# A change to a kernel

A Trainium2 kernel in raw Bass. Each change is traced through the code before it is run; then its result is given, and at the end why.

## The inputs

From the reference program:

~~~python
D_MODEL = 1024
BATCH = 1
SEQ = 512
DEPTH = 2
DEC_BATCH = 8
DEC_SEQ = 1
PAST_LEN = 4096
PAGE_SIZE = 128
N_MIXERS = 2
N_A_LAYERS = (DEPTH + 1) // 2
N_B_LAYERS = DEPTH // 2
D_CONV = D_MODEL
CONV_A_W = 3
D_RNN = D_MODEL
N_RG_BLOCKS = 8
RG_BLOCK = D_RNN // N_RG_BLOCKS
CONV_B_W = 4
RG_C = 8.0
N_GROUPS = 4
EXP_PER_GROUP = 8
N_EXPERTS = N_GROUPS * EXP_PER_GROUP
TOP_K = 2
D_EXPERT = 512
MOE_BLOCK = 128
ALPHA = (2.0 * DEPTH) ** 0.25
BETA = (8.0 * DEPTH) ** -0.25
LN_EPS = 1e-5
kernel_name = "hybrid_shortconv_rglru_hmoe_step"
~~~

The reference program's inputs, by name, type and shape:

~~~text
x_prompt: float32 [1, 512, 1024]
x_sample: float32 [8, 1, 1024]
state_conv_a: float32 [1, 8, 2, 1024]
state_conv_b: float32 [1, 8, 3, 1024]
state_h: float32 [1, 8, 1024]
a_w_in: float32 [1, 1024, 3072]
a_conv_w: float32 [1, 3, 1024]
a_w_out: float32 [1, 1024, 1024]
b_w_in: float32 [1, 1024, 2048]
b_conv_w: float32 [1, 4, 1024]
b_conv_b: float32 [1, 1024]
b_gate_a_w: float32 [1, 8, 128, 128]
b_gate_a_b: float32 [1, 1024]
b_gate_x_w: float32 [1, 8, 128, 128]
b_gate_x_b: float32 [1, 1024]
b_lambda: float32 [1, 1024]
b_w_out: float32 [1, 1024, 1024]
ln1_g: float32 [2, 1024]
ln1_b: float32 [2, 1024]
ln2_g: float32 [2, 1024]
ln2_b: float32 [2, 1024]
moe_w_group: float32 [2, 1024, 4]
moe_w_expert: float32 [2, 1024, 32]
moe_w_gate: float32 [2, 32, 1024, 512]
moe_w_up: float32 [2, 32, 1024, 512]
moe_w_down: float32 [2, 32, 512, 1024]
~~~

## The kernel

This version passes the check below. Parts that the changes do not touch are left out, as marked.

~~~python
from contextlib import ExitStack
import concourse.bass as bass
from concourse import mybir
F32 = mybir.dt.float32
BF16 = mybir.dt.bfloat16
I32 = mybir.dt.int32
ALU = mybir.AluOpType
ACT = mybir.ActivationFunctionType
AX = mybir.AxisListType.X
P = 128
D = 1024
KT = D // P
SEQ = 512
DEC = 8
T = SEQ + DEC
TT = 104
NT = T // TT
LAST = SEQ - (NT - 1) * TT
HALF = T // 2
DEPTH = 2
# ... lines 21 to 27 left out
NE = GROUPS * EPG
# ... lines 29 to 35 left out
OVER = T * TOPK // CAP
NBLK = NE + OVER
MAXQ = -(-T // CAP) - 1
RING = 9
SLOT = KT * FE
BIG = 1.0e30
NOROW = 4096
CONSTS = 18
NODEST = 8192
WA, WB = 3, 4
R_SA = 0
R_WA = R_SA + DEC * (WA - 1)
R_SB = R_WA + WA
# ... lines 49 to 61 left out
POS_IN = (0, U_IN[0] + U_OUT + 3 * NE)
POS_OUT = (POS_IN[0] + U_IN[0], POS_IN[1] + U_IN[1])
POS_EXP = (POS_OUT[0] + U_OUT, POS_OUT[1] + U_OUT)
UNROLL = 3
HEAD = 2 * UNROLL
SUMS, TURN_END, SPREAD = 3, 4, 5
FIRST_BANK = (0, 2, 4, 6, 0)
SUM_BANK = (5, 0)
ON_TENSOR = ((0, 1, 1, 1, 1), (0, 1, 2, 2, 2))
TURN_BANKS = ((4, 7), (2, 3))
FIRST_ORDER = (0, 2, 1, 3, 4)
WARM = 12
PAIR = (0, 1, 2, 1, 2, 0, 1, 2)
NC = GROUPS + NE
# ... lines 76 to 95 stand in the diff
        return 3
    return 2 if POS_IN[1] <= pos < POS_OUT[1] else 1
def load_target(pos):
    return sum(16 * unit_dmas(p) for p in range(pos % RING, pos + 1, RING))
def freed_after(pos):
    return pos + 1 + sum(pos >= p for p in POS_EXP)
def rows_target(l, j, n):
    return 16 * (l * len(range(j, END, UNROLL)) + n)
def build(nc, a, outs):
    y_prompt, y_sample, na_p, na_s, nb_p, nb_s, nh_p, nh_s = outs
    with ExitStack() as ctx:
# ... lines 107 to 112 left out
        x1_dram = [nc.dram_tensor(f"x1_{l}", [T, D], F32).ap() for l in range(DEPTH)]
        rows_dram = nc.dram_tensor("yrows", [T + P - TT, TOPK, D], F32).ap()
        half_rows = rows_dram.rearrange("t k (h n) -> (t k h) n", h=2)
        ring = sb("ring", [P, RING, SLOT])
        A = sb("A", [P, KT * T])
        Bt = sb("Bt", [P, KT * T])
        C = sb("C", [P, 6 * D])
# ... lines 120 to 127 left out
        before = sb("before", [TT, TT], BF16)
# ... lines 129 to 145 left out
        hT = Bt[:, :].rearrange("p (k t) -> p k t", k=KT)
# ... lines 147 to 149 left out
        tmp = [C[:, i * T:(i + 1) * T] for i in range(9)]
        pad = C[:, 9 * T:10 * T + WB - 1]
        xk = [C[:TT, i * D:(i + 1) * D] for i in range(NT)]
        sq, sq_sum = (C[:, T:2 * T], C[:, 4 * T:5 * T]), C[:, 0:T]
        wb = C[:, 2 * T:2 * T + KT * NC].rearrange("p (k c) -> p k c", k=KT)
        csum = C[:, 2 * T + KT * NC:2 * T + (KT + 2) * NC].rearrange("p (a c) -> p a c", a=2)
        lT = C[:NC + 2, 3 * T:4 * T]
        new_rows = C[:20, 5 * D:6 * D]
        gain, shift = Bt[:TT, 0:D], Bt[:TT, D:2 * D]
        pick_rows = [[ring[:, ring_slot(POS_EXP[l] + 3 * (END - 1) + i // 2), (i % 2) * 2 * D:(i % 2 + 1) * 2 * D]
# ... lines 160 to 197 left out
        endT = Bt[:, 2 * D:2 * D + T]
# ... lines 199 to 204 left out
        assert 2 * D + T + 9 * TT <= rt[0], rt[0]
        scaled_ident = Bt[:TT, 2 * D + T:2 * D + T + 9 * TT].rearrange("p (c t) -> p c t", c=9)
        last_ident = new_cols.rearrange("p c s -> p (c s)")[:TT, :TT]
        def spare(n):
            return ring[:, 2 + n // 2, W3 + (n % 2) * KH * P:W3 + (n % 2 + 1) * KH * P]
        def weight_part(c, j, k):
            w = ring[:, ring_slot(c), :W3].rearrange("p (k j q) -> p k j q", k=KT, j=3)
            return w[:, k * KH:(k + 1) * KH, j, :]
        def sum_part(u, n):
            return spare(3 * (u % 2) + n).rearrange("p (k q) -> p k q", k=KH)
        def token_part(k, hf):
            return xT[:, k * KH:(k + 1) * KH, hf * HALF:(hf + 1) * HALF]
        pieces = ([C[:, 6 * T + n * HALF:6 * T + (n + 1) * HALF] for n in range(6)]
                  + [Bt[:, 6 * T + n * HALF:6 * T + (n + 1) * HALF] for n in range(4)]
                  + [ring[:, 6 + n // 3, W3 + (n % 3) * HALF:W3 + (n % 3 + 1) * HALF] for n in range(6)])
# ... lines 220 to 229 left out
        dve_c = sem("dve_c")
        act_c = sem("act_c")
        setup_mm = sem("setup_mm")
        setup_dve = sem("setup_dve")
        setup_act = sem("setup_act")
        loaded = sems("loaded", RING)
        first_in = sems("first_in", 2)
        freed = sem("freed")
        L = range(DEPTH)
        mm_in = [sem(f"mm_in{l}") for l in L]
        mm_gate = sem("mm_gate")
        ev_a = [sem(f"ev_a{l}") for l in L]
        ev_b = [sem(f"ev_b{l}") for l in L]
        h_done = [sem(f"h_done{l}") for l in L]
# ... lines 244 to 266 left out
        xn_done = sem("xn_done")
        x1_out = sem("x1_out")
# ... lines 269 to 327 left out
        w_in0 = a["a_w_in"][0].rearrange("(k p) (j m q) -> p k j m q", k=KT, j=3, m=KT)
# ... lines 329 to 345 left out
        def _(sp):
            def room(pos, off=0):
                if pos >= RING:
                    sp.wait_ge(freed, freed_after(pos - RING) + off)
            def expert(l, pos, e, off=0):
                for u, w in enumerate((gates, ups, downs)):
                    s = ring_slot(pos + u)
                    if pos + u - RING == POS_EXP[l]:
                        half = KT * FE // 2
                        sp.wait_ge(freed, freed_after(POS_EXP[l]) - 1)
                        sp.dma_start(ring[:, s, :half], w[l][e][:, :half]).then_inc(loaded[s], 16)
                        room(pos)
                        sp.dma_start(ring[:, s, half:], w[l][e][:, half:]).then_inc(loaded[s], 16)
                        continue
# ... lines 360 to 377 stand in the diff
                for j in range(2):
                    out = ring[:, ring_slot(pos), :].rearrange("p (k j q) -> p k j q", k=KT, j=2)
                    sp.dma_start(out[:, :, j, :], w_in1[:, :, j, m, :]).then_inc(loaded[ring_slot(pos)], 16)
            def prompt_in(i):
                sp.dma_start(xfull[:, i, :], a["x_prompt"][0, i * TT:i * TT + P, :]).then_inc(x_in[i], 16)
# ... lines 383 to 395 stand in the diff
                        if m == KT // 2 - 1:
                            sp.wait_ge(sq2_ok, NT)
                        input_unit1(m)
                    pos = POS_IN[1] + KT // 2
                    room(pos)
                    for j, w in enumerate((w_ga, w_gx)):
                        out = ring[:, ring_slot(pos), j * D:(j + 1) * D].rearrange("p (n q) -> p n q", n=KT)
                        sp.dma_start(out, w).then_inc(loaded[ring_slot(pos)], 16)
                    router_weights(sp, 1)
                for u in range(U_OUT):
                    pos = POS_OUT[l] + u
                    room(pos)
                    out = ring[:, ring_slot(pos), :].rearrange("p (k n) -> p k n", k=KT)
                    sp.dma_start(out, w_out[l][:, :, u * FE:(u + 1) * FE]).then_inc(loaded[ring_slot(pos)], 16)
                if l == 0:
                    sp.wait_ge(zero_ok, 1)
                    for i in range(NT + 1):
                        n_ = TT if i < NT else P - TT
                        sp.dma_start(rows_dram[i * TT:i * TT + n_].rearrange("t k (h n) -> t (k h) n", h=2),
                                     zeros[:n_].unsqueeze(1).broadcast_to([n_, 2 * TOPK, 512])).then_inc(zero_out, 16)
                    sp.dma_start(na_s[0, :, 0, :], a["state_conv_a"][0, :, 1, :]).then_inc(state_out, 16)
                    sp.dma_start(nb_s[0, :, 0:2, :], a["state_conv_b"][0, :, 1:3, :]).then_inc(state_out, 16)
                for e in range(HEAD):
                    expert(l, POS_EXP[l] + 3 * e, e)
                with sp.Fori(0, TRIPS) as i:
# ... lines 421 to 424 left out
                sp.wait_ge(idx_ok[l], 3)
                n_over = sp.value_load(over_i[0:1, OVER:OVER + 1], min_val=0, max_val=OVER)
                with sp.If(n_over > 0):
                    sp.wait_ge(y_mm[l], END)
                    with sp.Fori(0, n_over) as o:
                        sp.wait_ge(v_y[l], o + 1)
                        e = sp.value_load(over_i[0:1, bass.ds(o, 1)], min_val=0, max_val=NE - 1)
                        for u, w in enumerate((gates, ups, downs)):
                            s = ring_slot(POS_EXP[l] + 3 * (END - 1) + u)
                            out = ring[:, s, :] if u < 2 else ring[:, s, :].rearrange("p (h n) -> p h n", h=2)
                            sp.dma_start(out, w[l][e]).then_inc(v_load[l], 16)
                    sp.wait_ge(over_done[l], 1)
                sp.nop()
            rows_back(1)
            sp.wait_ge(x_done2, NT)
            sp.dma_start(y_sample[:, 0, :], xk[NT - 1][LAST:]).then_inc(final_out, 16)
        @block.gpsimd
        def _(pool):
            n = [0]
            def step(ins):
                n[0] += 1
                ins.then_inc(pool_c, 1)
                pool.wait_ge(pool_c, n[0])
# ... lines 448 to 470 left out
            pool.iota(destid[:, :, :], pattern=[[2, TOPK], [4 * TT, NT]], base=-NODEST, channel_multiplier=4,
                      allow_small_or_imprecise_dtypes=True).then_inc(consts, 1)
            pool.iota(rev[:, :], pattern=[[-1, NE]], base=NE, channel_multiplier=0,
                      allow_small_or_imprecise_dtypes=True).then_inc(consts, 1)
            pool.wait_ge(consts, CONSTS)
# ... lines 476 to 482 stand in the diff
                pool.wait_ge(turned1, NT * (l + 1))
                pool.wait_ge(idx_ok[l], 1)
                def gather(e):
                    if e >= UNROLL:
                        pool.wait_ge(t_mm[l], e - UNROLL + 2)
                    pool.indirect_dma_start(
                        out=xg[e % UNROLL], out_offset=None, in_=x1_dram[l],
                        in_offset=bass.IndirectOffsetOnAxis(ap=idx[:, e:e + 1], axis=0),
                        bounds_check=T - 1, oob_is_err=False,
                    ).then_inc(gath[UNROLL * l + e % UNROLL], 16)
                def scatter(rows, where, done):
                    pool.indirect_dma_start(
                        out=half_rows, out_offset=bass.IndirectOffsetOnAxis(ap=where, axis=0),
                        in_=rows, in_offset=None, bounds_check=2 * TOPK * T - 1, oob_is_err=False,
                    ).then_inc(done, 16)
# ... lines 498 to 509 left out
                with pool.If(n_over > 0):
# ... lines 511 to 514 left out
                    with pool.Fori(0, n_over) as o:
# ... lines 516 to 519 left out
                        pool.indirect_dma_start(
                            out=xg[0], out_offset=None, in_=x1_dram[l],
                            in_offset=bass.IndirectOffsetOnAxis(ap=cur[:, 0:1], axis=0),
                            bounds_check=T - 1, oob_is_err=False,
# ... lines 524 to 535 left out
        def _(pe):
            def product(bank, lhs, rhs, first=False, ks=range(KT)):
                for k in ks:
                    mm = pe.matmul(bank, lhs(k), rhs(k), start=(k == 0), stop=(k == KT - 1))
                    if k == 0 and first:
                        mm.then_inc(freed, 1)
                return mm
            def first_turn(i):
                pe.wait_ge(x_in[i], 16 if i < NT - 1 else 32)
                if i == NT - 1:
                    pe.wait_ge(setup_dve, 1)
                    pe.wait_ge(setup_act, 1)
                turn_tile(xtok[:, i, :], (FIRST_BANK[i], FIRST_BANK[i] + 1)).then_inc(setup_mm, 1)
            def turn_tile(x, banks):
                xv = x.rearrange("r (k p) -> r k p", k=KT)
                for k in range(KT):
                    mm = pe.transpose(ps[:, banks[k // 4], (k % 4) * TT:(k % 4 + 1) * TT], xv[:, k, :],
# ... lines 553 to 557 left out
            def conv_product(c, j, n, hf, first=False):
                s = ring_slot(c)
                return product(ps[:, 2 * (n % 4) + hf, :HALF],
                               lambda k: ring[:, s, (k * 3 + j) * P:(k * 3 + j + 1) * P],
                               lambda k: xT[:, k, hf * HALF:(hf + 1) * HALF], first=first)
            pe.wait_ge(consts, CONSTS)
            warm(WARM)
            for i in FIRST_ORDER:
                first_turn(i)
            pe.wait_ge(setup_dve, NT)
            pe.wait_ge(setup_act, NT)
# ... lines 569 to 595 stand in the diff
                     weight_part(c + 1, j, 1), weight_part(c, j, 1))[i]
                x = {0: token_part(0, 0), 4: token_part(1, 1), 6: token_part(1, 0)}
                t = {1: 1, 2: 2, 3: 0, 5: 3}
# ... lines 599 to 625 stand in the diff
                s = ring_slot(pos)
                pe.wait_ge(loaded[s], load_target(pos))
                col = (1 - jj) * 2 * P + (c % 2) * P
                return product(ps[:, 2 * jj + hf, :HALF],
                               lambda k: ring[:, s, k * FE + col:k * FE + col + P],
                               lambda k: xT[:, k, hf * HALF:(hf + 1) * HALF],
                               first=(c % 2 == 0 and jj == 0 and hf == 0), ks=ks)
            EARLY = KT - 2
            def out_part(l, m, lo, hi, free=False):
                for hf in range(2):
                    for k in range(lo, hi):
                        s = ring_slot(POS_OUT[l] + m // FT)
                        col = k * FE + (m % FT) * P
                        mm = pe.matmul(ps[:, 2 * PAIR[m] + hf, :HALF], ring[:, s, col:col + P],
                                       hT[:, k, hf * HALF:(hf + 1) * HALF], start=(k == 0), stop=(k == KT - 1))
                        if free and hf == 0 and k == lo:
                            mm.then_inc(freed, free)
                return mm
            for l in L:
                if l == 1:
                    def rg_gates(c):
                        s = ring_slot(POS_IN[1] + KT // 2)
                        pe.wait_ge(xc_done, c + 1)
                        if c == 0:
                            pe.wait_ge(loaded[s], load_target(POS_IN[1] + KT // 2))
                        else:
                            pe.wait_ge(sig_ok, 2 * c)
                        for g in range(2):
                            for hf in range(2):
                                mm = pe.matmul(ps[:, 4 + 2 * g + hf, :HALF],
                                               ring[:, s, g * D + c * P:g * D + (c + 1) * P],
                                               tmp[6 + c % 2][:, hf * HALF:(hf + 1) * HALF],
                                               start=True, stop=True)
                                if c == KT - 1 and g == 0 and hf == 0:
                                    mm.then_inc(freed, 1)
# ... lines 661 to 663 left out
                    for c in range(KT):
                        for jj in range(2):
                            if c >= 1:
                                pe.wait_ge((ev_a[1], ev_b[1])[jj], c)
                                input_product(c, jj, 0)
                            input_product(c, jj, 1).then_inc(mm_in[1], 1)
# ... lines 670 to 679 left out
                def logits(m, free=0):
# ... lines 681 to 683 left out
                    for hf in range(2):
                        mm = pe.matmul(ps[:NC + 2, 6 + hf, :HALF], wr[:, m, :], xT[:, m, hf * HALF:(hf + 1) * HALF],
                                       start=(m == 0), stop=False)
                        if free and hf == 0:
                            mm.then_inc(freed, free)
                def turn_token(i):
                    if i >= 3:
                        pe.wait_ge(xn_done, 2 * NT * l + i - 2)
                    for m in range(KT):
                        mm = pe.transpose(ps[:TT, 2 * (i % 3) + m // 4, (m % 4) * P:(m % 4 + 1) * P],
                                          xT[:, m, i * TT:(i + 1) * TT], ident[:, :])
# ... lines 695 to 701 stand in the diff
                out_part(l, 0, 0, EARLY, free=(6, 0)[l])
                if l == 1:
                    pe.wait_ge(ev_b[1], KT)
                    out_part(l, 1, 0, EARLY)
                    rg_gates(KT - 1)
                    pe.wait_ge(sig_ok, 2 * KT)
                    out_part(l, 2, 0, EARLY, free=1)
                    pe.wait_ge(h_done[1], KT - 1)
                    for m in range(3):
                        out_part(l, m, EARLY, KT - 1)
                pe.wait_ge(h_done[l], KT)
                for m in range(KT):
# ... lines 714 to 719 left out
                    done = ((EARLY, 0, 0), (KT - 1, KT - 1, KT - 1))[l]
                    if m == FT:
                        pe.wait_ge(loaded[ring_slot(POS_OUT[l] + 1)], load_target(POS_OUT[l] + 1))
                    out_part(l, m, done[m] if m < 3 else 0, KT, free=int(m == FT)).then_inc(out_mm, 1)
# ... lines 724 to 726 left out
                for part in range(2):
                    pe.wait_ge((zsum_ok, zsq_ok)[part], (KT - 1 + part) * (l + 1))
                    for hf in range(2):
                        mm = pe.matmul(ps[:NC + 2, 6 + hf, :HALF], wsq[:, :],
                                       (sq_sum, sq[(KT - 1) % 2])[part][:, hf * HALF:(hf + 1) * HALF],
# ... lines 732 to 751 left out
                pe.wait_ge(xn_done, 2 * NT * l + NT)
# ... lines 753 to 773 left out
                def turn_rows(x, done, free=False, halves=False):
                    xv = x.rearrange("r (p k) -> r k p", k=KT)
                    for k in range(KT):
                        mm = pe.transpose(ps[:, k // 4, (k % 4) * P:(k % 4 + 1) * P], xv[:, k, :], ident[:, :])
                        if free and k == 0:
                            mm.then_inc(freed, 1)
                        if halves and k == KT // 2 - 1:
                            mm.then_inc(done, 1)
                    mm.then_inc(done, 1)
                def project(u, slot, free, first=False):
                    for k in range(KT):
                        if first and k % 4 == 0:
                            pe.wait_ge(t_sb[l], k // 4 + 1)
                        for hf in range(2):
                            col = k * FE + hf * FH
                            mm = pe.matmul(ps[hf * ROWS:(hf + 1) * ROWS, 3, u * FH:(u + 1) * FH],
                                           xgT[:, k, :], ring[:, slot, col:col + FH],
                                           start=(k == 0), stop=(k == KT - 1))
                            if free and (k, hf) in (((KT // 2 - 1, 1) if first else (0, 0)), (KT - 1, 1)):
                                mm.then_inc(freed, 1)
                    return mm
                spare = [ring_slot(POS_EXP[l] + 3 * (END - 1) + u) for u in range(3)]
                def spread_norm(q, g, b):
                    for n_, (r, h, bank) in enumerate(((g, 0, 5), (g, 1, 6), (b, 0, 7), (b, 1, 5))):
# ... lines 798 to 804 left out
                def turn_hidden(done, free=False):
                    gv = gated.rearrange("r (p k) -> r k p", k=2)
                    for c in range(2):
                        mm = pe.transpose(ps[:, 4, c * P:(c + 1) * P], gv[:, c, :], ident[:, :])
                        if free and c == 0:
                            mm.then_inc(freed, 1)
                    mm.then_inc(done, 1)
                def down(slot, done):
                    for m in range(FT):
                        at = (m % 2) * P + (m // 2) * ROWS
                        for nh in range(2):
                            mm = pe.matmul(ps[nh * ROWS:(nh + 1) * ROWS, 2, :], hidT[:, at:at + ROWS],
                                           ring[:, slot, m * D + nh * 512:m * D + (nh + 1) * 512],
                                           start=(m == 0), stop=(m == FT - 1))
                    mm.then_inc(done, 1)
                def expert(e, e0, trip=0, more=True, sums_too=False):
                    pos = POS_EXP[l] + 3 * e0
                    slots = [ring_slot(pos + u) for u in range(3)]
                    if e0 > 0:
                        pe.wait_ge(t_sb[l], e + 2)
                    pe.wait_ge(loaded[slots[0]], load_target(pos) + trip * 16)
                    project(0, slots[0], True, first=(e0 == 0))
                    pe.wait_ge(loaded[slots[1]], load_target(pos + 1) + trip * 16)
# ... lines 828 to 837 left out
                    pe.wait_ge(loaded[slots[2]], load_target(pos + 2) + trip * 16)
# ... lines 839 to 851 left out
                turn_rows(xg[0], t_mm[l], halves=True)
# ... lines 853 to 914 left out
                for i in range(NT):
# ... lines 916 to 919 left out
                    if l == 0:
# ... lines 921 to 923 left out
                        pe.wait_ge(xn_done, NT + i + 1)
# ... lines 925 to 927 left out
                        turn_tile(xk[i], TURN_BANKS[i % 2]).then_inc(turned2, 1)
# ... lines 929 to 934 left out
        def _(act):
            n = [0]
            def step(ins):
                n[0] += 1
                ins.then_inc(act_c, 1)
                act.wait_ge(act_c, n[0])
# ... lines 941 to 946 left out
            rows_in(R_WA, WA, a["a_conv_w"][0])
# ... lines 948 to 956 left out
            for n_, i in enumerate(FIRST_ORDER):
                act.wait_ge(setup_mm, n_ + 1)
                act.activation(xT[:, 4:8, i * TT:(i + 1) * TT],
                               ps[:, FIRST_BANK[i] + 1, :4 * TT].rearrange("p (k t) -> p k t", k=4),
                               ACT.Copy).then_inc(setup_act, 1)
            act.wait_ge(lam_ok, 1)
            act.activation(spx[:, 2, :], spx[:, 1, :], ACT.Exp, scale=-1.0).then_inc(lam_ok, 1)
            def halves(v):
                return v.rearrange("p (a b) -> p a b", a=2)
# ... lines 966 to 973 stand in the diff
                        for j, name in enumerate(("ln1_g", "ln1_b")):
                            act.dma_start(gb[:, 2 * l + j, :], a[name][l].rearrange("(p k) -> p k", k=KT)
# ... lines 976 to 982 stand in the diff
                if l == 1:
                    def recurrence_gates(c):
                        act.wait_ge(mm_gate, 2 * c + 1)
                        if c >= 1:
                            act.wait_ge(h_done[1], c)
                        act.activation(halves(tmp[2]), banks(2), ACT.Sigmoid,
                                       bias=feat[:, c, R_GA:R_GA + 1]).then_inc(sig_ok, 1)
                        act.wait_ge(mm_gate, 2 * c + 2)
                        act.activation(halves(tmp[3]), banks(3), ACT.Sigmoid,
                                       bias=feat[:, c, R_GX:R_GX + 1]).then_inc(sig_ok, 1)
                        act.wait_ge(sig_ok, 2 * c + 2)
                        act.activation(tmp[4], tmp[2], ACT.Exp, scale=spx[:, 0, c:c + 1]).then_inc(decay_ok, 1)
                        act.activation(tmp[5], tmp[2], ACT.Tanh, scale=spx[:, 0, c:c + 1]).then_inc(decay_ok, 1)
                        act.wait_ge(gelu_in, c + 1)
                        act.activation(tmp[8], tmp[8], ACT.Tanh, scale=GELU_C).then_inc(gelu_ok, 1)
                        act.wait_ge(sq_in, c + 1)
                        act.activation(tmp[2], tmp[2], ACT.Sqrt).then_inc(sq_ok, 1)
                    act.wait_ge(lam_ok, 3)
                    for c in range(KT):
                        act.wait_ge(mm_in[1], 2 * c + 1)
                        act.wait_ge(xc_done, c) if c >= 1 else act.wait_ge(pad_ok, 2)
                        act.activation(pad[:, WB - 1:].rearrange("p (a b) -> p a b", a=2), banks(0),
                                       ACT.Copy).then_inc(ev_a[1], 1)
                        act.wait_ge(mm_in[1], 2 * c + 2)
                        if c >= 2:
                            act.wait_ge(h_done[1], c - 1)
                        act.activation(halves(tmp[c % 2]), banks(1), ACT.Copy).then_inc(ev_b[1], 1)
# ... lines 1010 to 1012 left out
                def norm_rows(q, scale):
                    for n_, (out, h, bank) in enumerate(((gain, 0, 5), (gain, 1, 6), (shift, 0, 7), (shift, 1, 5))):
                        act.wait_ge(bc_mm, 4 * q + n_ + 1)
                        act.activation(out[:, h * 512:(h + 1) * 512], ps[:TT, bank, :], ACT.Copy,
# ... lines 1017 to 1023 left out
                act.wait_ge(h_done[l], KT)
# ... lines 1025 to 1029 left out
                act.activation(new_rows[:n_new].rearrange("r (a b) -> r a b", a=2), ps[:n_new, 0:2, :],
                               ACT.Copy).then_inc(st_sb, 1)
# ... lines 1032 to 1035 left out
                else:
                    act.dma_start(nb_p[0, 0], new_rows[0:3]).then_inc(state_out, 16)
                    act.dma_start(nb_s[0, :, 2, :], new_rows[3:11]).then_inc(state_out, 16)
                    act.dma_start(nh_p[0], new_rows[11:12]).then_inc(state_out, 16)
                    act.dma_start(nh_s[0], new_rows[12:20]).then_inc(state_out, 16)
                for m in range(3, KT):
# ... lines 1042 to 1052 stand in the diff
                act.activation(s5[:, 8, :], s5[:, 7, :], ACT.Exp).then_inc(e_ok, 1)
                act.wait_ge(state_out, 16 * (4, 8)[l])
                step(act.activation(gated[:TT, :1], half_neg[:, :1], ACT.Silu))
                def expert(e, e0, trip=0):
                    act.wait_ge(gu_mm[l], e + 1)
                    act.wait_ge(hid_ok[l], e)
# ... lines 1059 to 1063 left out
                    act.activation(yo[j], ps[:, 2, :], ACT.Copy).then_inc(y_act[l], 1)
# ... lines 1065 to 1078 left out
                with act.If(n_over > 0):
                    all_rows_out(act, l)
                    with act.Fori(0, n_over) as o:
# ... lines 1082 to 1084 left out
                        act.activation(yo[0], ps[:, 2, :], ACT.Copy).then_inc(v_ya[l], 1)
# ... lines 1086 to 1088 left out
                def spread(i):
                    act.wait_ge(mean_ok, NT * l + i + 1)
                    act.activation(picks[l][i][:, 0, :], xk[i], ACT.Square, bias=stat[:, 5, i:i + 1], scale=1.0 / 32,
                                   accum_out=stat[:, 6, i:i + 1]).then_inc(sq2_ok, 1)
                def normal(i):
                    act.wait_ge(norm_ok, l + 1 + l * NT + i + 1)
                    act.activation(xk[i], xk[i], ACT.Identity, bias=stat[:, 4, i:i + 1],
                                   scale=stat[:, 3, i:i + 1]).then_inc(xn_done, 1)
# ... lines 1097 to 1103 left out
                def result(i):
                    rows = prompt_rows(i)
                    act.wait_ge(x_done2, i + 1)
                    act.dma_start(y_prompt[0, i * TT:i * TT + rows, :], xk[i][:rows]).then_inc(final_out, 16)
# ... lines 1108 to 1118 left out
        def _(dve):
            n = [0]
            def step(ins):
                n[0] += 1
                ins.then_inc(dve_c, 1)
                dve.wait_ge(dve_c, n[0])
            def tsc(out, x, s1, op, s2=None, op1=None):
                return dve.tensor_scalar(out, x, s1, s2, op, op1) if op1 else dve.tensor_scalar(out, x, s1, None, op)
            tt, stt = dve.tensor_tensor, dve.scalar_tensor_tensor
            for nh in range(2):
                dve.memset(dest_base[nh * ROWS:(nh + 1) * ROWS, :], float(NODEST + nh)).then_inc(consts, 1)
            for n_, i in enumerate(FIRST_ORDER):
# ... lines 1131 to 1140 stand in the diff
            dve.wait_ge(lam_ok, 2)
            u, s, s2, y = spx[:, 2, :], spx[:, 4, :], spx[:, 5, :], spx[:, 0, :]
            step(tsc(s2, u, 2.0, ALU.add))
            step(dve.reciprocal(s, s2))
            step(tt(s, s, u, ALU.mult))
            step(tt(s2, s, s, ALU.mult))
            step(tsc(y, s2, 1.0 / 17, ALU.mult))
            for k in range(7, 0, -1):
                step(stt(y, y, 1.0 / (2 * k + 1), s2, ALU.add, ALU.mult))
# ... lines 1150 to 1153 left out
            def state_taps(l, r_state, r_w, taps):
                out = conv0[:, l, :, :]
                for w in range(taps):
                    st = feat[:, :, r_state + w:r_state + DEC * taps:taps]
                    wv = feat[:, :, r_w + w:r_w + w + 1].broadcast_to([P, KT, DEC])
                    t = out if w == 0 else tmp[4][:, :KT * DEC].rearrange("p (c s) -> p c s", c=KT)
# ... lines 1160 to 1165 left out
            state_taps(0, R_SA, R_WA, WA - 1)
            state_taps(1, R_SB, R_WB, WB - 1)
            dve.memset(pad[:, :WA - 1], 0.0).then_inc(pad_ok, 1)
            dve.wait_ge(pad_ok, 1)
            def halves(v):
                return v.rearrange("p (a b) -> p a b", a=2)
            def banks(pair):
                return ps[:, 2 * pair:2 * pair + 2, :HALF]
            def tap(r, c):
                return feat[:, c, r:r + 1]
            def convolve(c, scratch, out):
                dve.tensor_copy(new_cols[:, c, :10], pad[:, SEQ:SEQ + 10])
                step(tsc(scratch[:, :SEQ], pad[:, :SEQ], tap(R_WA, c), ALU.mult))
# ... lines 1179 to 1216 stand in the diff
                out = ((hT[:, c, :], hT[:, c + 1, :]), (tmp[0], tmp[1]), (tmp[2], tmp[3]))[j]
                low, high = [o[:, :HALF] for o in out], [o[:, HALF:] for o in out]
# ... lines 1219 to 1225 stand in the diff
                    n[0] += 1
                    dve.wait_ge(ev_b[0], n[0])
                added(2, ta, p1, p6)
                added(3, tb, ta, p7)
                added(4, high[1], tb, p5)
                added(4, ta, ta, p5)
# ... lines 1232 to 1241 stand in the diff
                add_parts(u)
                for n_ in range(2):
                    if j == 2:
                        step(tt(pad[:, WA - 1:WA - 1 + T], tmp[2 + n_], tmp[n_], ALU.mult))
                        convolve(c + n_, tmp[2 + n_], tmp[n_])
                    if j == 0:
                        tt(hT[:, c + n_, :], hT[:, c + n_, :], tmp[n_], ALU.mult).then_inc(h_done[0], 1)
            def st(r, i):
                return stat[:, r, i:i + 1]
            for l in L:
                if l == 1:
                    R, I, DEC_A, TH, G1 = tmp[2], tmp[3], tmp[4], tmp[5], tmp[8]
                    dve.wait_ge(xn_done, 2 * NT)
                    dve.wait_ge(turned2, NT)
                    dve.memset(pad[:, :WB - 1], 0.0).then_inc(pad_ok, 1)
                    def conv(c):
                        x = tmp[6 + c % 2]
                        dve.wait_ge(ev_a[1], c + 1)
                        if c >= 2:
                            dve.wait_ge(h_done[1], c - 1)
                        dve.tensor_copy(new_cols[:, c, :11], pad[:, SEQ:SEQ + 11])
                        step(tsc(G1[:, :SEQ], pad[:, :SEQ], tap(R_WB, c), ALU.mult, tap(R_BB, c), ALU.add))
                        step(stt(G1[:, :SEQ], pad[:, 1:SEQ + 1], tap(R_WB + 1, c), G1[:, :SEQ], ALU.mult, ALU.add))
                        dve.tensor_copy(G1[:, SEQ:], conv0[:, 1, c, :])
                        step(stt(G1[:, :SEQ], pad[:, 2:SEQ + 2], tap(R_WB + 2, c), G1[:, :SEQ], ALU.mult, ALU.add))
                        stt(x, pad[:, WB - 1:], tap(R_WB + 3, c), G1, ALU.mult, ALU.add).then_inc(xc_done, 1)
                        dve.wait_ge(xc_done, c + 1)
                    def recurrence(c):
                        x, g = tmp[6 + c % 2], tmp[c % 2]
                        if c >= 1:
                            dve.wait_ge(h_done[1], c)
                        dve.wait_ge(ev_b[1], c + 1)
# ... lines 1274 to 1289 left out
                        stt(hT[:, c, :], G1, 0.5, TH, ALU.mult, ALU.mult).then_inc(h_done[1], 1)
# ... lines 1291 to 1302 left out
                for m in range(KT):
                    dve.wait_ge(out_mm, KT * l + m + 1)
                    stt(halves(xT[:, m, :]), halves(xT[:, m, :]), ALPHA, banks(PAIR[m]), ALU.mult, ALU.add).then_inc(zT_done, 1)
# ... lines 1306 to 1327 left out
                step(stt(stat[:, 2, :], raw[:, :, NC + 1], 1.0 / D, stat[:, 1, :], ALU.mult, ALU.subtract))
                tsc(stat[:, 2, :], stat[:, 2, :], 0.0, ALU.max, LN_EPS, ALU.add).then_inc(var_ok, 1)
                step(tt(lgm, by_token(stat[:, 0, :]), by_logit(0), ALU.mult))
                step(tt(lg, raw[:, :, :NC], lgm, ALU.subtract))
# ... lines 1332 to 1366 left out
                tt(v5(7), v5(5), v5(4), ALU.subtract).then_inc(d_ok, 1)
                tt(gsh, gl, over(v5(0), GROUPS), ALU.subtract).then_inc(gsh_ok, 1)
# ... lines 1369 to 1382 left out
                for h in range(2):
                    b = slice(h * ROWS, h * ROWS + Q)
                    ins = tsc(idx[b, :NE], ps[b, 5, :NE], float(NOROW), ALU.add)
                ins.then_inc(idx_ok[l], 1)
                for k in range(TOPK):
                    ins = tt(ohdest[:, k], oh[:, k], over(destid[:, k, :], NE), ALU.mult)
                ins.then_inc(hot_ok, 1)
# ... lines 1390 to 1399 left out
                step(tt(start, cum, nbl, ALU.subtract))
# ... lines 1401 to 1405 left out
                def overflow():
# ... lines 1407 to 1410 left out
                    step(tt(v10(7), v10(7), v10(5), ALU.subtract))
# ... lines 1412 to 1417 left out
                    for k in range(TOPK):
                        b = slice(k * NT, (k + 1) * NT)
                        tt(blkdest[:, b, :], blkhot[:, b, :], over(destid[:, k, :], OVER), ALU.mult)
                        ins = tt(blkhot[:, b, :], blkhot[:, b, :], over(tokid[:, :], OVER), ALU.mult)
                    ins.then_inc(hot_ok, 1)
# ... lines 1423 to 1436 left out
                def turned_rows(done, half, ready, v):
                    dve.wait_ge(done, v)
# ... lines 1439 to 1466 left out
                def residual(i):
                    step(tt(xk[i], xk[i], gain, ALU.mult))
# ... lines 1469 to 1485 left out
                for e in range(END):
# ... lines 1487 to 1494 left out
                    if e == SPREAD + 1:
                        dve.wait_ge(bc_ok, 4 * (l + 1))
                        dve.wait_ge(x1_out, 16 * NT * (l + 1))
                    if SPREAD < e <= SPREAD + NT:
                        ins = residual(e - SPREAD - 1)
                    if e == SPREAD + NT:
                        ins.then_inc(scaled, 1)
# ... lines 1502 to 1535 left out
                def deviation(i):
# ... lines 1537 to 1539 left out
                    stt(picks[l][i][:, 1, :], xk[i], st(1, i), gain, ALU.add, ALU.mult).then_inc(dev_ok, 1)
                def affine(i):
                    dve.wait_ge(rstd_ok, n2 + i + 1)
                    dve.wait_ge(dev_ok, i + 1)
                    stt(xk[i], picks[l][i][:, 1, :], st(3, i), shift, ALU.mult, ALU.add).then_inc(x_done2, 1)
# ... lines 1545 to 1587 left out
~~~

## The check

Each version is built for the chip and then run in the instruction-level simulator with its race detector on. The run must end, and the outputs must be finite and agree with the reference within bounds. A version can fail by a data race, a semaphore race, a deadlock, NaN or inf, wrong values, a read of memory that it has not written, or a refusal by the build. The simulator fills memory that was never written with NaN and refuses most reads of bytes that still belong to an earlier tile.

## Change 1, to the kernel above

~~~diff
--- before.py
+++ after.py
@@ -76,20 +76,20 @@
 TRIPS = (NE - HEAD - 1) // UNROLL
 TAIL = range(HEAD + TRIPS * UNROLL, NE - 1)
 END = NE - 1
-UNITS = [(c, j) for c in range(2, KT, 2) for j in (1, 2, 0)]
+UNITS = [(c, j) for c in range(0, KT, 2) for j in (1, 2, 0)][1:]
 TURNING = (4, 5, 3)
 FIXED = (None, 6, 7, 0, 1, 2)
 FREED_BY = (None, 1, 2, 4, 5, 6)
 KH = KT // 2
-PLAIN = 3 * 2
+PLAIN = 2
 W3 = KT * 3 * P
 def part_bank(u, i):
     return TURNING[-u % 3] if i == 0 else TURNING[(1 - u) % 3] if i == 6 else FIXED[i]
 def ring_slot(pos):
     return pos % RING
 def unit_dmas(pos):
-    if pos == 0:
-        return 1
+    if pos < 2:
+        return 2
     if pos - RING in POS_EXP:
         return 2
     if pos < U_IN[0]:
@@ -360,18 +360,14 @@
                     room(pos + u, off)
                     out = ring[:, s, :] if u < 2 else ring[:, s, :].rearrange("p (h n) -> p h n", h=2)
                     sp.dma_start(out, w[l][e]).then_inc(loaded[s], 16)
-            def input_unit0(c):
-                for j in range(3):
-                    out = ring[:, ring_slot(c), :KT * 3 * P].rearrange("p (k j q) -> p k j q", k=KT, j=3)
-                    sp.dma_start(out[:, :, j, :], w_in0[:, :, j, c, :]).then_inc(loaded[ring_slot(c)], 16)
+            def input_piece0(c, j, done):
+                out = ring[:, ring_slot(c), :W3].rearrange("p (k j q) -> p k j q", k=KT, j=3)
+                sp.dma_start(out[:, :, j, :], w_in0[:, :, j, c, :]).then_inc(done, 16)
             def rows_back(l):
                 all_rows_out(sp, l)
                 sp.wait_ge(scaled, l + 1)
                 for i in range(NT):
                     sp.dma_start(pick_rows[l][i], rows_dram[i * TT:i * TT + P]).then_inc(rows_in_sb[i], 16)
-            def first_unit(j):
-                out = ring[:, 0, :KT * 3 * P].rearrange("p (k j q) -> p k j q", k=KT, j=3)
-                sp.dma_start(out[:, :, j, :], w_in0[:, :, j, 0, :]).then_inc(first_in[2 - j] if j else loaded[0], 16)
             def input_unit1(m):
                 pos = POS_IN[1] + m
                 room(pos)
@@ -383,13 +379,16 @@
             prompt_in(0)
             prompt_in(1)
             sp.dma_start(xtok[:LAST, NT - 1, :], a["x_prompt"][0, SEQ - LAST:, :]).then_inc(x_in[NT - 1], 16)
-            first_unit(1)
-            first_unit(2)
-            first_unit(0)
+            input_piece0(0, 1, first_in[1])
+            input_piece0(1, 1, first_in[0])
+            for j in (2, 0):
+                for c in range(2):
+                    input_piece0(c, j, loaded[ring_slot(c)])
             for l in L:
                 if l == 0:
-                    for c in range(1, KT):
-                        input_unit0(c)
+                    for c in range(2, KT):
+                        for j in range(3):
+                            input_piece0(c, j, loaded[ring_slot(c)])
                 else:
                     rows_back(0)
                     for m in range(KT // 2):
@@ -476,7 +475,7 @@
             for l in L:
                 pool.wait_ge(var_ok, l + 1 + l * NT)
                 pool.tensor_tensor(stat[:, 3, :], stat[:, 2, :], half_neg[:, :], ALU.pow).then_inc(rstd_ok, 1)
-                for i in range(NT):
+                for i in range(1, NT, 2):
                     pool.wait_ge(xn_done, 2 * NT * l + i + 1)
                     pool.dma_start(x1_dram[l][i * TT:(i + 1) * TT, :], xk[i]).then_inc(x1_out, 16)
                 pool.wait_ge(x1_out, 16 * NT * (l + 1))
@@ -569,27 +568,14 @@
             pe.wait_ge(first_in[1], 16)
             conv_product(0, 1, 0, 0)
             conv_product(0, 1, 0, 1).then_inc(mm_in[0], 1)
-            pe.wait_ge(first_in[0], 16)
-            conv_product(0, 2, 1, 0)
-            conv_product(0, 2, 1, 1).then_inc(mm_in[0], 1)
             pe.wait_ge(row_in, 16 * 13)
             for r in range(KT):
                 mm = pe.transpose(ps[:, 6 + r // 4, (r % 4) * NROW:(r % 4 + 1) * NROW], rowt[:, r * P:(r + 1) * P],
                                   ident[:NROW, :NROW])
             mm.then_inc(setup_mm, 1)
-            pe.wait_ge(loaded[0], load_target(0))
-            conv_product(0, 0, 2, 0)
-            conv_product(0, 0, 2, 1).then_inc(mm_in[0], 1)
-            pe.wait_ge(setup_dve, NT + 1)
-            for c in range(1, 2):
-                s = ring_slot(c)
-                pe.wait_ge(loaded[s], load_target(c))
-                for jj, j in enumerate((1, 2, 0)):
-                    n = 3 * c + jj
-                    if n >= 4:
-                        pe.wait_ge((ev_a[0], ev_b[0], h_done[0])[(n - 4) % 3], (n - 4) // 3 + 1)
-                    conv_product(c, j, n, 0, first=(jj == 0))
-                    conv_product(c, j, n, 1).then_inc(mm_in[0], 1)
+            pe.wait_ge(first_in[0], 16)
+            conv_product(1, 1, 1, 0)
+            conv_product(1, 1, 1, 1).then_inc(mm_in[0], 1)
             def fast_part(u, i):
                 c, j = UNITS[u]
                 w = (weight_part(c, j, 0), sum_part(u, 0), sum_part(u, 1), weight_part(c + 1, j, 0), sum_part(u, 2),
@@ -599,27 +585,23 @@
                 for k in range(KH):
                     mm = pe.matmul(ps[:, part_bank(u, i), :HALF], w[:, k, :],
                                    x[i][:, k, :] if i in x else pieces[4 * t[i] + k], start=(k == 0), stop=(k == KH - 1))
-                    if u == 0 and i == 0 and k == 0:
-                        mm.then_inc(freed, 1)
+                    if u == 2 and i == 0 and k == 0:
+                        mm.then_inc(freed, 2)
                 mm.then_inc(mm_in[0], 1)
             for u, (c, j) in enumerate(UNITS):
-                if u % 3 == 0:
-                    for n in (c, c + 1):
-                        pe.wait_ge(loaded[ring_slot(n)], load_target(n))
+                for n in (c, c + 1):
+                    pe.wait_ge(loaded[ring_slot(n)], load_target(n))
                 for i in range(7):
                     if i == 1:
                         pe.wait_ge(setup_dve, NT + 3 + u)
                     if u == 0:
-                        if i in (0, 5):
-                            pe.wait_ge(h_done[0], 1 + i // 5)
-                        if i == 1:
-                            pe.wait_ge(ev_a[0], 2)
-                        if i == 3:
-                            pe.wait_ge(ev_b[0], 2)
+                        if i in (3, 5):
+                            pe.wait_ge(ev_a[0], 1 + i // 5)
                     elif i == 0:
-                        pe.wait_ge(ev_b[0], 2 + 7 * (u - 1))
+                        if u > 1:
+                            pe.wait_ge(ev_b[0], 7 * (u - 1))
                     else:
-                        pe.wait_ge(ev_b[0], 2 + 7 * (u - 1) + (7 if i == 6 else FREED_BY[i]))
+                        pe.wait_ge(ev_b[0], 7 * (u - 1) + (7 if i == 6 else FREED_BY[i]))
                     fast_part(u, i)
             def input_product(c, jj, hf, ks=range(KT)):
                 pos = POS_IN[1] + c // 2
@@ -695,7 +677,7 @@
                     mm.then_inc(turned1, 1)
                 pe.wait_ge(h_done[l], EARLY)
                 if l == 0:
-                    pe.wait_ge(ev_b[0], 2 + 7 * len(UNITS) - 2)
+                    pe.wait_ge(ev_b[0], 7 * len(UNITS) - 2)
                 if l == 1:
                     pe.wait_ge(ev_a[1], KT)
                 pe.wait_ge(loaded[ring_slot(POS_OUT[l])], load_target(POS_OUT[l]))
@@ -966,8 +948,8 @@
             def banks(pair):
                 return ps[:, 2 * pair:2 * pair + 2, :HALF]
             for c in range(2):
-                act.wait_ge(mm_in[0], 3 * c + 1)
-                act.activation(halves(tmp[c % 2]), banks((3 * c) % 4), ACT.Copy).then_inc(ev_a[0], 1)
+                act.wait_ge(mm_in[0], c + 1)
+                act.activation(halves(tmp[c]), banks(c), ACT.Copy).then_inc(ev_a[0], 1)
                 if c == 1:
                     router_weights(act, 0)
                     for l in L:
@@ -976,7 +958,8 @@
                                           ).then_inc(gb_in, 16)
             for u in range(len(UNITS)):
                 act.wait_ge(mm_in[0], PLAIN + 7 * u + 1)
-                act.wait_ge(ev_b[0], 2 + 7 * max(u - 1, 0))
+                if u >= 2:
+                    act.wait_ge(ev_b[0], 7 * (u - 1))
                 act.activation(tmp[5][:, (u % 2) * HALF:(u % 2 + 1) * HALF], ps[:, part_bank(u, 0), :HALF], ACT.Copy
                                ).then_inc(ev_a[0], 1)
             for l in L:
@@ -1042,11 +1025,17 @@
                     square(m)
                 act.wait_ge(lt_mm, l + 1)
                 act.activation(lT[:, HALF:], ps[:NC + 2, 7, :HALF], ACT.Copy).then_inc(lt_act, 1)
+                def store(i):
+                    act.wait_ge(xn_done, 2 * NT * l + i + 1)
+                    act.dma_start(x1_dram[l][i * TT:(i + 1) * TT, :], xk[i]).then_inc(x1_out, 16)
                 act.wait_ge(norm_ok, l + 1 + l * NT)
                 for i in range(NT):
                     act.wait_ge(turned1, NT * l + i + 1)
                     act.activation(xk[i].rearrange("r (a b) -> r a b", a=2), ps[:TT, 2 * (i % 3):2 * (i % 3) + 2, :],
                                    ACT.Identity, bias=stat[:, 4, i:i + 1], scale=stat[:, 3, i:i + 1]).then_inc(xn_done, 1)
+                    if i % 2 == 1:
+                        store(i - 1)
+                store(NT - 1)
                 act.wait_ge(gsh_ok, l + 1)
                 act.activation(gex, gsh, ACT.Exp).then_inc(gex_ok, 1)
                 act.wait_ge(d_ok, l + 1)
@@ -1131,10 +1120,35 @@
                 dve.wait_ge(setup_mm, n_ + 1)
                 dve.tensor_copy(xT[:, 0:4, i * TT:(i + 1) * TT],
                                 ps[:, FIRST_BANK[i], :4 * TT].rearrange("p (k t) -> p k t", k=4)).then_inc(setup_dve, 1)
+            def token_sums():
+                dve.wait_ge(setup_act, NT)
+                for k in range(KH):
+                    t1, t2, t3, t4 = (pieces[4 * t + k] for t in range(4))
+                    b = [[token_part(a_, hf)[:, k, :] for hf in range(2)] for a_ in range(2)]
+                    step(tt(t1, b[0][1], b[0][0], ALU.subtract))
+                    step(tt(t2, b[1][1], t1, ALU.subtract))
+                    tt(t3, b[1][1], b[0][1], ALU.subtract)
+                    ins = tt(t4, b[1][0], t2, ALU.subtract)
+                ins.then_inc(setup_dve, 1)
+            def weight_sums(u):
+                c, j = UNITS[u]
+                for n in (c, c + 1):
+                    dve.wait_ge(loaded[ring_slot(n)], load_target(n))
+                if u >= 2:
+                    dve.wait_ge(mm_in[0], PLAIN + 7 * (u - 1))
+                a11, a12 = weight_part(c, j, 0), weight_part(c, j, 1)
+                a21, a22 = weight_part(c + 1, j, 0), weight_part(c + 1, j, 1)
+                s2, s3, s4 = (sum_part(u, n) for n in range(3))
+                step(tt(s3, a11, a21, ALU.subtract))
+                step(tt(a21, a21, a22, ALU.add))
+                step(tt(s2, a21, a11, ALU.subtract))
+                tt(s4, a12, s2, ALU.subtract).then_inc(setup_dve, 1)
+            token_sums()
+            weight_sums(0)
             dve.wait_ge(setup_mm, NT + 1)
             dve.tensor_copy(feat[:, :, :].rearrange("p (a c) r -> p a (c r)", a=2), ps[:, 6:8, :4 * NROW]
                             ).then_inc(setup_dve, 1)
-            dve.wait_ge(setup_dve, NT + 1)
+            dve.wait_ge(setup_dve, NT + 3)
             lam = feat[:, :, R_LAM]
             step(tsc(spx[:, 3, :], lam, -1.0, ALU.mult))
             tt(spx[:, 1, :], spx[:, 3, :], lam, ALU.max).then_inc(lam_ok, 1)
@@ -1179,38 +1193,6 @@
                 dve.tensor_copy(scratch[:, SEQ:], conv0[:, 0, c, :])
                 step(stt(scratch[:, :SEQ], pad[:, 1:SEQ + 1], tap(R_WA + 1, c), scratch[:, :SEQ], ALU.mult, ALU.add))
                 step(stt(out, pad[:, WA - 1:WA - 1 + T], tap(R_WA + 2, c), scratch, ALU.mult, ALU.add))
-            def plain(c):
-                dve.wait_ge(mm_in[0], 3 * c + 2)
-                dve.wait_ge(ev_a[0], c + 1)
-                u = pad[:, WA - 1:WA - 1 + T]
-                tt(halves(u), banks((3 * c + 1) % 4), halves(tmp[c % 2]), ALU.mult).then_inc(ev_b[0], 1)
-                dve.wait_ge(ev_b[0], c + 1)
-                convolve(c, tmp[2], tmp[3])
-                dve.wait_ge(mm_in[0], 3 * c + 3)
-                tt(halves(hT[:, c, :]), banks((3 * c + 2) % 4), halves(tmp[3]), ALU.mult).then_inc(h_done[0], 1)
-            def token_sums():
-                dve.wait_ge(setup_act, NT)
-                for k in range(KH):
-                    t1, t2, t3, t4 = (pieces[4 * t + k] for t in range(4))
-                    b = [[token_part(a_, hf)[:, k, :] for hf in range(2)] for a_ in range(2)]
-                    step(tt(t1, b[0][1], b[0][0], ALU.subtract))
-                    step(tt(t2, b[1][1], t1, ALU.subtract))
-                    tt(t3, b[1][1], b[0][1], ALU.subtract)
-                    ins = tt(t4, b[1][0], t2, ALU.subtract)
-                ins.then_inc(setup_dve, 1)
-            def weight_sums(u):
-                c, j = UNITS[u]
-                for n in (c, c + 1):
-                    dve.wait_ge(loaded[ring_slot(n)], load_target(n))
-                if u >= 2:
-                    dve.wait_ge(mm_in[0], PLAIN + 7 * (u - 1))
-                a11, a12 = weight_part(c, j, 0), weight_part(c, j, 1)
-                a21, a22 = weight_part(c + 1, j, 0), weight_part(c + 1, j, 1)
-                s2, s3, s4 = (sum_part(u, n) for n in range(3))
-                step(tt(s3, a11, a21, ALU.subtract))
-                step(tt(a21, a21, a22, ALU.add))
-                step(tt(s2, a21, a11, ALU.subtract))
-                tt(s4, a12, s2, ALU.subtract).then_inc(setup_dve, 1)
             ta, tb = tmp[4][:, :HALF], tmp[4][:, HALF:]
             def add_parts(u):
                 c, j = UNITS[u]
@@ -1219,7 +1201,7 @@
                 p6, p7, p5, p3, p4, p2 = (ps[:, part_bank(u, i), :HALF] for i in range(1, 7))
                 p1 = tmp[5][:, (u % 2) * HALF:(u % 2 + 1) * HALF]
                 dve.wait_ge(ev_a[0], 3 + u)
-                n = [2 + 7 * u]
+                n = [7 * u]
                 def added(ready, dst, x, y_):
                     dve.wait_ge(mm_in[0], PLAIN + 7 * u + ready)
                     tt(dst, x, y_, ALU.add).then_inc(ev_b[0], 1)
@@ -1232,10 +1214,6 @@
                 added(5, high[0], ta, p3)
                 added(6, low[1], tb, p4)
                 added(7, low[0], p1, p2)
-            plain(0)
-            token_sums()
-            weight_sums(0)
-            plain(1)
             for u, (c, j) in enumerate(UNITS):
                 if u + 1 < len(UNITS):
                     weight_sums(u + 1)
~~~

### Trace

1. The hunks in order.
 - Constants: `UNITS` goes from 9 to 11 entries, starting (0,2),(0,0),(2,1); `PLAIN` 6→2; `unit_dmas` gives 2 for positions 0 and 1.
 - SP: `input_piece0` replaces two loaders; slots 0 and 1, `first_in`, `loaded[0..1]`.
 - Pool: stores only tiles 1 and 3 of x1.
 - PE: two plain products (banks 0-1, 2-3), row transposes in banks 6-7, `freed` +2 at u=2, new `ev_b` and `ev_a` waits.
 - ACT: two copies into tmp[0], tmp[1]; loop wait; `store` of tiles 0, 2, 4.
 - DVE: `token_sums` and `weight_sums(0)` move before the feat copy; `plain` goes; `n = [7 * u]`.

2. Units. The full list is (0,1),(0,2),(0,0),(2,1),...,(6,0), 12 long; [1:] leaves 11. At u=0 j=2, u=1 j=0, u=2 (2,1). The product (·,1) for c=0,1 is plain. `out` for j=2 is (tmp[2],tmp[3]), for j=1 (tmp[0],tmp[1]), for j=0 hT. The DVE loop's j==2 branch multiplies tmp[2+n_] by tmp[n_], which ACT wrote, then convolves into tmp[n_]. At j==0 hT is multiplied by tmp[n_]. This matches the algebra of `plain`: j=1 times j=2, convolved, times j=0.

3. Load counts. Slot 0 receives j=2 and j=0, 32; the j=1 piece goes to `first_in[1]`. `load_target(0)`=32, and position 1 likewise. Positions 2..7 get three DMAs each; the remainder of `unit_dmas` is unchanged. Position 9 on slot 0 adds onto 32, consistent. Each `first_in` semaphore gets one DMA and is awaited at 16.

4. `weight_sums(0)` reads weight_part(0,2,·) and (1,2,·) after `loaded` 32. It overwrites a21 = part of slot 1, j=2, k 0-3. The plain PE product reads j=1 of slot 1: disjoint. PE fast_part u=0, i=3 uses weight_part(c+1,j,0); does it want a21 raw or summed? The sum gives a21+a22, as before the change, and i≥1 waits `setup_dve`. The i=0 part reads weight_part(0,j,0)=a11, which is never overwritten.

5. `setup_dve` numbering. First five turn copies: 5. token_sums 6, weight_sums(0) 7, feat copy 8 = NT+3, weight_sums(u) 8+u. PE at i==1 waits NT+3+u: u=0 needs 8, so feat is copied as well; u=1 needs 9, i.e. weight_sums(1). The DVE's own wait NT+3 after feat is met by its own 8. PE's last sums wait is 8+10=18, produced by weight_sums(10). Does u=0 deadlock on feat? The feat copy waits `setup_mm` NT+1, incremented by PE's row transposes ahead of its `first_in[0]` wait. It is reached.

6. Is `setup_dve` a semaphore race? All increments are on DVE in queue order, so the count names the writer.

7. `sum_part` memory. spare(n) is ring slot 2+n//2, above W3. u even: spares 0,1,2 in slots 2 and 3; u odd: spares 3,4,5 in slots 3 and 4. `pieces` lie in slots 6 and 7 above W3, in C from 6T to 9T, and in Bt from 6T to 8T. W3=3072 while SLOT is KT*FE=4096; loads for positions 2..7 write [:W3] only. Position 8 and 9 are slots 8 and 0. No overlap. Bt 6T..8T is hT[6], hT[7], written only at c=6.

8. hT[6..7] holds pieces t3 and t4's share, and pieces 6,7,8,9 are Bt. The unit writing hT[6], hT[7] is (6,0), u=10, last. Its `added` writes into out land after products that use pieces. The order is the fixed one: piece parts i=1,2,3,5 precede i=4,6 in PE order, and `added` to low[0] comes at ready 7. But high[1] is written at ready 4 (i up to 3), and high[0] at ready 5, while part i=5 reads t[5]=3 pieces 12..15. Pieces 10..15 are in the ring, so i=5 is safe. t=1 pieces 4-7 (i=1) and t=2 pieces 8-11 (i=2): 6..9 in Bt, read by parts 1 and 2, done by ready 3. t=0, part 3, pieces 0-3 in C. Closed by mm_in ≥ PLAIN+7u+4 for the first write.

9. Pieces in C: 6T+0..5 HALF = tmp[6], tmp[7], tmp[8]. `convolve` uses tmp[2..3], tmp[0..1] and pad at 9T. tmp[4], tmp[5] are ta/tb and p1. `state_taps` uses tmp[4]. No clash. Does the early token_sums collide with xtok, xfull or rowt, still live? Those aliases' lines are left out. In the old order plain(0) came first, and DVE's `plain` waited for `mm_in` 2 only. Token sums wait `setup_act` NT, so turn transposes (which read xtok) are complete through `setup_mm` 5. But `rowt` is read by PE row transposes and written by DMAs from ACT (`rows_in`), and formerly token_sums followed the wait `setup_mm` NT+1. If `rowt` lay under C 6T..9T, Bt 6T..8T, or slots 6, 7, this would race; its declaration is unprinted. Also the scalars of step spx: separate.

10. PSUM. PE conv_product n=0 banks 0,1; n=1 banks 2,3. Rows banks 6,7. At u=0 part banks: i=0 `TURNING[0]`=4; i=1 6; 2 7; 3 0; 4 1; 5 2; 6 `TURNING[1]`=5. Turn banks FIRST_BANK 0,2,4,6 are drained: PE waits setup_dve NT and setup_act NT. i=0 in bank 4: drained. i=1 in bank 6 needs the feat copy: 8 closes it. i=3 in bank 0 waits ev_a 1 (i=3: 1+0), i=5 waits ev_a 2 (1+1) for bank 2. i=4 bank 1 is covered by ev_a 1, whose copy reads both banks.

11. u=1. i=0: TURNING[-1%3=2]=3. Bank 3 holds the n=1 high half, read by ACT copy 1; at u=0 i=5 PE already waited ev_a 2. Good. i=1..5 wait ev_b FREED_BY = 1,2,4,5,6 of unit 0. i=1 bank 6 = p6, whose first add is ev_b 1. i=2 bank 7 (p7) at 2. i=3 bank 0 = p5: used in adds 3 and 4, so 4. i=4 bank 1 p3 at 5, i=5 bank 2 p4 at 6. i=6 TURNING[0]=4: the bank of u=0's p1, read by ACT. Its wait is ev_b 7, and DVE's adds follow `ev_a` 3. Fine.
 u=2 i=0: TURNING[-2%3=1]=5, u=0's i=6 bank; wait ev_b 7*(1)=7, met after its p2 add. i=6: TURNING[-1%3=2]=3, u=1's i=0; waits ev_b 14. Good.

12. ACT: u=0 waits mm_in 3, writes tmp[5] half 0; u=1 half 1; u=2 half 0 needs ev_b 7, all adds of u=0. u=10 needs 63. PE i=0 of u=1 has no ev wait, and mm_in=10. Does mm_in total agree: 2+77. `state_taps` has no tmp[5].

13. DVE reads tmp[0..1] in the j==2 branch after ev_a 3: copies 1 and 2 are earlier ACT increments. pad: the write at pad WA-1 follows pad_ok. For each `added` the DVE waits its ev_b n. n starts at 0: at u=0 the first wait is 1, and last 7. At u=10 it ends 77. Final PE wait 77-2=75: two adds remain (p4, p2), the last of banks 2 and TURNING[(1-10)%3=0]=4. out_part l=0 m=0 writes banks 0,1: freed at 74. With `out_part` then using banks 2,4 after h_done KT. Good, and logits banks 6,7 are long freed.

14. tmp[0..1] write by u=2 (2,1) against reads by j=0 multiplies of u=1: both DVE, WAR covered by the awaited steps of `weight_sums(3)` between them. RAW: hT written by `added` then multiplied; awaited ev_b. `convolve` out: step. tmp[4] by state_taps before adds: its steps are awaited in unprinted lines.

15. `freed`. Old: two first-product increments? c=1 first=True gave +1 and UNITS u=0 +1... `freed_after(0)`=1: position 9 loads slot 0 once c=0 is consumed. Now +2 at u=2, k=0: after u=1's products complete in order, so positions 0 and 1 are free for PE. DVE reads of slots 0/1: weight_sums(1) finished before u=1 i=1. Subsequent units' frees: old total before out_part was 2, then free=(6,0)[0] adds 6, giving 8. Same. SP position 8 has room trivially; deadlock is absent since units 2..7 load without room. Position 8 is U_OUT's first.

16. x1 stores. Pool stores i=1,3; ACT i=0,2,4: 5 × 16, total 80 per layer. Waits for 16*NT*(l+1) hold on Pool and DVE. Layer mixing: layer 1 increments come after all layer-0 waits? x1_out waits: Pool waits 80 before gathers; DVE waits 80 at e==6, and ACT's layer 1 is far beyond. `store(i)` waits xn_done 10l+i+1, its own engine's; xn_done shares later increments but counts fit. ACT's DMA is queued after turned1 copies; store(i-1) needs only i. PE turn_token i≥3 waits xn_done i-2, no cycle. xk overwritten by residual waits x1_out full. A DRAM gather reads after full 80.

17. h_done: with plain gone, increments are 2 per j=0 unit at u=1,4,7,10 → 8 = KT. PE's `h_done` EARLY=6 at u=7. Clean.
 ACT squares or xT rewrites unaffected. `sq2_ok`, `rows_back` untouched.

18. ACT's second copy precedes router_weights into `wr`; the wb alias is C 2T.., inside tmp[2], at layer tail only. The definition of router_weights is left out; its target formerly came after mm_in 4, now after 2, which the skipped lines alone could judge.

19. Weighing. Load, bank, ring, `ev_b` and `freed` counts all close. The riskiest new access is token_sums writing `pieces` while PE may still read `rowt`; the aliasing line is unseen, and pieces lie high in C, Bt and ring tails. For xtok the `setup_act` NT wait closes it. Numerically, eleven fast units add slight error over nine. The forecast is a pass.

Verdict before the run: it passes the check (chance of passing: 77 in 100).

### Result

The version failed with a data race.

~~~text
RaceCondition: Single-core race (core 0)
READ(A) without proper synchronization with prior op WRITE(A) which is DVE instruction #4, but this READ is only synchronized with DVE instructions through #3.
Prior Instruction I-5101 : DVE TensorCopy wait:S[setup_mm]>=2 out=[dt.float32@A_set+208:[[4160, 128], [520, 4], [1, 104]]] in=[dt.float32@ps_set+2048:[[4096, 128], [1, 416]]]  update:S[setup_dve]++1
Current Instruction I-5109 : DVE TensorTensor wait:S[setup_act]>=5 out=[dt.float32@C_set+3120:[[6144, 128], [1, 260]]] in=[dt.float32@A_set+260:[[4160, 128], [1, 260]], dt.float32@A_set:[[4160, 128], [1, 260]]] op=AluOpType.subtract  update:S[dve_c]++1
~~~

## Trying a fix

The message: `token_sums`' first subtract on DVE, I-5109, reads xT at A+260 and A+0, 260 columns each, while DVE instruction #4 wrote 104 columns from A+208, tile 2, second in `FIRST_ORDER`. The ranges overlap. The read's `setup_act` >= 5 covers ACT's half, k 4 to 7. For k 0 to 3 it proves only DVE #3, the first copy: PE awaits `setup_dve` 1 before the last tile's turn. DVE queue order does not make a read after write safe. Before the change, `dve.wait_ge(setup_dve, NT + 1)` stood ahead of `token_sums()`; the hoisted call now precedes any such wait. A repair must make DVE await all five copies. `setup_dve` at NT counts exactly those; waiting inside `token_sums` keeps the new order. `weight_sums(0)` reads loaded weights, and the feat readers wait NT+3.

~~~diff
--- before.py
+++ after.py
@@ -1123,4 +1123,5 @@
             def token_sums():
                 dve.wait_ge(setup_act, NT)
+                dve.wait_ge(setup_dve, NT)
                 for k in range(KH):
                     t1, t2, t3, t4 = (pieces[4 * t + k] for t in range(4))
~~~

All five copies increment `setup_dve` ahead of the wait in DVE's own queue, so the count 5 is reached without a cycle, and later increments follow the wait. No count or byte of memory changes. The remaining risk is a second fault behind the first: the early writes to `pieces` could overlap something still live, such as `rowt`, whose place is left out. The printed bank, load and `ev_b` counts close, so a pass is likely. Chance of passing: 82 in 100.

The patched version stopped with an error in the simulator.

~~~text
RuntimeError: Attempt to update semaphore #159 x1_out in software dma but it must start at 0 and instead its value is 16
~~~

### A second try, on top of the first

The first try's fault is gone: the run now stops at x1_out, a fault the race hid. The Trainium skill's DMA page asks for a dedicated semaphore that is 0 at its first DMA use. Only Pool, whose DMAs are software-generated, used to raise x1_out. The change's `store` in ACT, a hardware-generated DMA, raises it too: `store(0)` makes it 16, the message's value, before Pool's update for tile 1. ACT's stores need another semaphore. `first_in[1]` serves without allocating one: SP, also hardware-generated, raises it to 16, PE awaits that before any store, and its printed use ends there. Pool makes `NT // 2` = 2 stores per layer, ACT 3, so Pool and DVE must await 32(l+1) on x1_out and 16+48(l+1) on `first_in[1]`.

~~~diff
--- before.py
+++ after.py
@@ -479,5 +479,6 @@
                     pool.wait_ge(xn_done, 2 * NT * l + i + 1)
                     pool.dma_start(x1_dram[l][i * TT:(i + 1) * TT, :], xk[i]).then_inc(x1_out, 16)
-                pool.wait_ge(x1_out, 16 * NT * (l + 1))
+                pool.wait_ge(x1_out, 16 * (NT // 2) * (l + 1))
+                pool.wait_ge(first_in[1], 16 + 16 * (NT - NT // 2) * (l + 1))
                 pool.wait_ge(turned1, NT * (l + 1))
                 pool.wait_ge(idx_ok[l], 1)
@@ -1028,5 +1029,5 @@
                 def store(i):
                     act.wait_ge(xn_done, 2 * NT * l + i + 1)
-                    act.dma_start(x1_dram[l][i * TT:(i + 1) * TT, :], xk[i]).then_inc(x1_out, 16)
+                    act.dma_start(x1_dram[l][i * TT:(i + 1) * TT, :], xk[i]).then_inc(first_in[1], 16)
                 act.wait_ge(norm_ok, l + 1 + l * NT)
                 for i in range(NT):
@@ -1474,5 +1475,6 @@
                     if e == SPREAD + 1:
                         dve.wait_ge(bc_ok, 4 * (l + 1))
-                        dve.wait_ge(x1_out, 16 * NT * (l + 1))
+                        dve.wait_ge(x1_out, 16 * (NT // 2) * (l + 1))
+                        dve.wait_ge(first_in[1], 16 + 16 * (NT - NT // 2) * (l + 1))
                     if SPREAD < e <= SPREAD + NT:
                         ins = residual(e - SPREAD - 1)
~~~

x1_out starts at 0 and is raised by Pool alone, to 32 and 64; `first_in[1]` goes from 16 to 64 and 112. Each wait counts every store through its layer, so gathers and `residual` still follow all five. PE's early wait for 16 precedes the stores, which depend on PE's later turns. No semaphore is added. A waiter on either semaphore in a left-out line could upset this, and faults later in the run may still be hidden. A pass is likely. Chance of passing: 84 in 100.

The patched version passed the check.

The pass confirms both repairs together: the wait on all five copies and the separate counts for Pool's and ACT's stores (the patched version was not run on a chip). They cure both faults. The split of the stores and the early `token_sums` stay; what goes is `first_in[1]` as a semaphore of one load. The pass does not show whether a semaphore count above 0 left by a hardware-generated DMA would harm Pool's update outside the simulator.

## Why change 1 failed

Two rules decide the case. By the Trainium skill's VectorE page, queue order does not make a same-engine read after write safe; before the change, `dve.wait_ge(setup_dve, NT + 1)` protected `token_sums`. By its DMA page, a DMA's semaphore is dedicated and is 0 at its first DMA use. ACT's first store did find `x1_out` at 0; the message refuses Pool's first software-generated update, which found 16. Before the change Pool was the only printed issuer on `x1_out`.

The VectorE page measured stale tails only without an intervening op. The named pair has copies between it. The last copy, tile 4, is adjacent to the read, but its tail is k=3 while the first read is k=0. Harm on a chip is therefore not settled.

The trace in hindsight. Step 9 went wrong. It says "Token sums wait `setup_act` NT, so turn transposes (which read xtok) are complete", which is true but tests only overwritten inputs. It never asked which engine writes the `xT` that `token_sums` reads. It also claims that the old `plain` "waited for `mm_in` 2 only". DVE had passed `dve.wait_ge(setup_dve, NT + 1)` first, and `plain` itself also waits `ev_a`. Step 5 quotes the wait now placed after the feat copy, yet does not note that `token_sums` had moved ahead of it.

Step 16 missed the second fault. It adds five stores to 80 per layer and checks the waits, but does not ask which kind of DMA raises the semaphore. Pool's are software-generated and ACT's hardware-generated, and in the run ACT's tile 0 came first.

Smaller slips did not cause a failure. Step 8 says that parts 1, 2, 3 and 5 precede 4 and 6, but PE issues part 4 before part 5, and the pieces in Bt, 6 to 9, belong to `t2` and `t3`. Step 13 says that banks 0 and 1 are freed at 74, but bank 1 holds p3, whose add is number 75; the wait for 75 covers it.

Step 19 ranks a possible `rowt` alias as the riskiest access and counts nothing against the stores. The printed hunks showed the missing wait and the shared semaphore before any run.

To carry over. When a change moves a block earlier on an engine, list every wait it used to follow, and for each buffer it reads name the writer, including the same engine, and the wait that still covers that writer. When it moves a DMA to another engine, check that its semaphore is not shared between software- and hardware-generated DMAs.
